# A change to a kernel

A Trainium2 kernel in Tile for eight cores. Each change is traced through the code before it is run; then its result is given, and at the end why.

## The inputs

From the reference program:

~~~python
D_MODEL = 2048
BATCH = 1
SEQ = 256
DEPTH = 2
HEAD_DIM = 128
MIX_WIDTH = D_MODEL
N_HEADS_A = MIX_WIDTH // (2 * HEAD_DIM)
N_HEADS_B = MIX_WIDTH // (2 * HEAD_DIM)
N_HEADS_C = MIX_WIDTH // HEAD_DIM
N_KV_C = N_HEADS_C // 4
GRID_W = 64
NA_ROW_WIN = 8
NA_COL_WIN = 16
DILATED_BRANCHES = ((128, 1), (512, 4), (2048, 16))
C_RADIUS = 128
BAND_BLOCK = 128
D_FF = 4 * D_MODEL
NORM_EPS = 1e-6
NEG_INF = -1e30
kernel_name = "hybrid_natten_dilated_swa_encoder"
_drawn_inputs = setup_float32
def setup_float32(seed: int = 0) -> dict:
    key = jax.random.key(0)
    ks = jax.random.split(key, 13)
    n_even = (DEPTH + 1) // 2
    n_odd = DEPTH // 2
    d = D_MODEL
    w_even_in = 3 * (N_HEADS_A + N_HEADS_B) * HEAD_DIM
    w_odd_in = (N_HEADS_C + 2 * N_KV_C) * HEAD_DIM
    f32 = jnp.float32
    return {
        'x': jax.random.normal(ks[0], (BATCH, SEQ, d), f32),
        'attn_norm': 1.0 + 0.02 * jax.random.normal(ks[1], (DEPTH, d), f32),
        'mlp_norm': 1.0 + 0.02 * jax.random.normal(ks[2], (DEPTH, d), f32),
        'w_mlp_in': jax.random.normal(ks[3], (DEPTH, d, D_FF), f32) * d ** -0.5,
        'w_mlp_out': jax.random.normal(ks[4], (DEPTH, D_FF, d), f32) * D_FF ** -0.5,
        'even_w_in': jax.random.normal(ks[5], (n_even, d, w_even_in), f32) * d ** -0.5,
        'even_rpb': 0.5 * jax.random.normal(ks[6], (n_even, N_HEADS_A, 2 * NA_ROW_WIN - 1, 2 * NA_COL_WIN - 1), f32),
        'even_w_out': jax.random.normal(ks[7], (n_even, MIX_WIDTH, d), f32) * MIX_WIDTH ** -0.5,
        'odd_w_qkv': jax.random.normal(ks[8], (n_odd, d, w_odd_in), f32) * d ** -0.5,
        'odd_sink': jax.random.normal(ks[9], (n_odd, N_HEADS_C), f32),
        'odd_w_out': jax.random.normal(ks[10], (n_odd, MIX_WIDTH, d), f32) * MIX_WIDTH ** -0.5,
        'final_norm': 1.0 + 0.02 * jax.random.normal(ks[11], (d,), f32),
    }
def setup_float32(seed=0):
    import zlib
    import numpy as np
    out = dict(_drawn_inputs(seed))
    spreads = {}
    factors = {'attn_norm': 5.169, 'odd_sink': 2.797, 'final_norm': 2.896}
    for name, (base, spread) in spreads.items():
        noise = np.random.default_rng([zlib.crc32(name.encode()), seed]).standard_normal(out[name].shape)
        drawn = base * np.exp(spread * noise) if base else spread * noise
        out[name] = __import__('jax').numpy.asarray(drawn.astype(out[name].dtype))
    for name, factor in factors.items():
        out[name] = (out[name] * factor).astype(out[name].dtype)
    return out
def setup_inputs():
    return {k: jnp.asarray(v).astype(jnp.bfloat16) for k, v in setup_float32(0).items()}
~~~

## The kernel

This version passes the check below. Parts that the changes do not touch are left out, as marked.

~~~python
import numpy as np
import ml_dtypes
import concourse.bass as bass
from concourse import mybir
AF = mybir.ActivationFunctionType
ALU = mybir.AluOpType
AX = mybir.AxisListType
BF = mybir.dt.bfloat16
F32 = mybir.dt.float32
HF = mybir.dt.float16
XS = 2.0 ** -5
DEPTH = 4
ET = mybir.EngineType
P = 128
T = 256
D = 2048
GROUPS = [list(range(8))]
ALL = ("core_a", "core_b", "hbm")
SCALE = 128.0 ** -0.5
EPS = 1e-6
NEG = -1e30
def input_shard_spec():
# ... lines 23 to 31 left out
def _tables():
    p = np.arange(P)
    k = np.arange(T)
    q = p[:, None, None] + 128 * np.arange(2)[None, :, None]
    dist = np.abs(q - k[None, None, :]).astype(np.float32)
    ident = np.eye(P, dtype=np.float32)
    flip = np.zeros((P, P), np.float32)
    flip[64 * (p // 64) + 63 - p % 64, p] = 1.0
    blk = (p[:, None] // 8 == p[None, :] // 8).astype(np.float32)
    far = np.where(dist <= 128, dist, np.float32(3e32))
    cb = np.concatenate(
        [ident, flip, dist.reshape(P, 512), far.reshape(P, 512), blk], axis=1
    ).astype(ml_dtypes.bfloat16)
    count = (
        (dist <= 64).astype(np.float32)
        + (q % 4 == k[None, None, :] % 4)
        + (q % 16 == k[None, None, :] % 16)
    )
    dil = np.where(count > 0, np.log(np.maximum(count, 1.0)), NEG).astype(np.float32)
    cq, ck = q % 64, k[None, None, :] % 64
    cs = np.clip(cq - 8, 0, 48)
    nat = np.where((ck >= cs) & (ck < cs + 16), 0.0, NEG).astype(np.float32)
    e = np.stack([nat.reshape(P, 512), dil.reshape(P, 512)])
    pc = np.zeros((8, 8), np.float32)
    for r in range(8):
        for j in range(2):
            if r >= 4:
                pc[r, j] = -(2.0 ** -(2 * (r - 4) + j + 1.0))
            pc[r, 2 + j] = -(2.0 ** (-8.0 * (2 * r + j + 1) / 16))
        pc[r, 4] = 1.0 if r < 4 else 0.0
    return cb, e, pc
def kernel(tc, ins, outs):
    nc = tc.nc
    with (
# ... lines 66 to 72 left out
def _body(tc, nc, ins, outs, wp, cp, bp, tp, pp):
    PE, DVE, ACT, POOL, SP = nc.tensor, nc.vector, nc.scalar, nc.gpsimd, nc.sync
    cb_np, e_np, pc_np = _tables()
    cb_d = nc.inline_tensor(cb_np, name="cbt")
    e_d = nc.inline_tensor(e_np, name="ebt")
    pc_d = nc.inline_tensor(pc_np, name="pct")
    def mm(out, lhsT, rhs, start, stop):
        return PE.matmul(out, lhsT=lhsT, rhs=rhs, start=start, stop=stop, skip_group_check=True)
    def big(name, dt=HF):
        return bp.tile([P, 8, T], dt, name=name, tag="big", bufs=12)
    def acc(name, dt=F32, shape=(P, 2, T)):
        return pp.tile(list(shape), dt, name=name, tag="acc", bufs=4)
    def mis(name, dt=F32, shape=(P, 2, T)):
        return pp.tile(list(shape), dt, name=name, tag="mis", bufs=4)
# ... lines 87 to 90 left out
    hold = []
    def after(inst, other):
        tc.add_manual_dep(
            inst.ins, other.ins.name, mybir.DependencyInfo(mybir.DependencyClass.Sync, mybir.DependencyReason.DATA)
        )
    def wdma(out, in_):
        i = SP.dma_start(out=out, in_=in_)
        while hold:
            after(i, hold.pop())
        if len(chain) >= DEPTH:
            after(i, chain[-DEPTH])
        chain.append(i)
    with tc.manual_schedule(engines={ET.PE, ET.DVE, ET.Activation, ET.Pool, ET.SP}):
        cb = cp.tile([P, 1408], BF, name="cb")
        x_sb = [big("x_sb0", BF), big("x_sb1", BF)]
        xv = [t[:].rearrange("p a b -> p (a b)") for t in x_sb]
        g_raw = cp.tile([22, P], BF, name="g_raw")
        warm = cp.tile([P, 1], F32, name="warm")
        DVE.memset(warm[:], 0.0)
        zero = cp.tile([P, T], BF, name="zero")
        DVE.memset(zero[:], 0.0)
        def spin(n, pool=acc):
            ps = pool("spin", F32, (P, T))
            for _ in range(n):
                mm(ps[:], zero[:, 0:P], zero[:], True, True)
        spin(15)
        def load_x(h, t, eng):
            eng.dma_start(
                out=xv[t][:, h * 1024 : h * 1024 + 1024], in_=x_d[t * P : (t + 1) * P, h * 1024 : h * 1024 + 1024]
            )
# ... lines 121 to 123 left out
        ACT.dma_start(out=g_raw[0:16, :], in_=ins["attn_norm"][0].rearrange("(c p) -> c p", p=P))
        pid = nc.partition_id()
        ACT.activation(warm[:], warm[:], AF.Exp)
        wa0 = wp.tile([P, 16, 768], BF, name="wa0", tag="wa", bufs=1)
        wv = win_d.rearrange("(c p) f -> p c f", p=P)
        def load_win(seg, lo, hi):
            SP.dma_start(
                wa0[:, lo:hi, seg * 256 : seg * 256 + 256],
                wv[:, lo:hi, bass.ds((pid % 4) * 256 + seg * 1024, 256)],
            )
        e_sb = cp.tile([P, 512], F32, name="e_sb")
        for lo in range(0, 16, 2):
            if lo == 14:
                SP.dma_start(out=cb[:, 128:768], in_=cb_d[:, 128:768])
                SP.dma_start(out=e_sb[:], in_=e_d[bass.ds(pid // 4, 1)].rearrange("o p f -> (o p) f"))
            load_win(0, lo, lo + 2)
            load_win(1, lo, lo + 2)
            if lo == 2:
                load_x(1, 0, SP)
                load_x(1, 1, SP)
        for lo in range(0, 16, 4):
            load_win(2, lo, lo + 4)
        xsl = cp.tile([P, 2, 256], BF, name="xsl")
        g_own = cp.tile([6, P], BF, name="g_own")
        SP.dma_start(
            out=g_own[0:2, :],
            in_=ins["attn_norm"][1, bass.ds(pid * 256, 256)].rearrange("(c p) -> c p", p=P),
        )
        SP.dma_start(out=g_own[2:6, :], in_=ins["mlp_norm"].rearrange("l (c p) -> (l c) p", p=P))
        pc = cp.tile([P, 8], F32, name="pc")
        POOL.dma_start(out=pc[:], in_=pc_d[bass.ds(pid, 1), :].to_broadcast([P, 8]))
        ident, flip, blk8 = cb[:, 0:128], cb[:, 128:256], cb[:, 1280:1408]
        def load_wo(t, src, lo=0, hi=4):
            v = src.rearrange("(c p) n -> p c n", p=P)
            for i in range(lo, hi):
                wdma(t[:, 4 * i : 4 * i + 4, :], v[:, 4 * i : 4 * i + 4, :])
        def wo_tile(name):
            return wp.tile([P, 16, 256], BF, name=name, tag="wo", bufs=1)
        def load_w1(l, lo=0, hi=16):
            order = [*range(0, 16, 2), *range(1, 16, 2)][lo:hi]
            for c in order:
                w1[l][c] = wp.tile([P, 1024], BF, name=f"w1_{l}_{c}", tag="w1", bufs=16)
                wdma(w1[l][c][:], ins["w_mlp_in"][l, c * P : (c + 1) * P, :])
        def load_w2(l, lo=0, hi=8):
            r = []
            for c in range(lo, hi):
                t = wp.tile([P, 2048], BF, name=f"w2_{l}_{c}", tag="w2", bufs=8)
                for h in range(2):
                    wdma(
                        t[:, h * 1024 : h * 1024 + 1024],
                        ins["w_mlp_out"][l, c * P : (c + 1) * P, h * 1024 : h * 1024 + 1024],
                    )
                r.append(t)
            return r
# ... lines 178 to 182 left out
        identf = cp.tile([P, P], F32, name="identf")
        identh = cp.tile([P, P], HF, name="identh")
        identx = cp.tile([P, P], HF, name="identx")
        onesf = cp.tile([P, P], F32, name="onesf")
        blkf = cp.tile([P, P], F32, name="blkf")
        onesb = cp.tile([P, 1], BF, name="onesb")
        epsb = cp.tile([P, 1], F32, name="epsb")
        POOL.memset(epsb[:], EPS)
        mhalf = cp.tile([P, 2], F32, name="mhalf")
# ... lines 192 to 197 left out
        gt = cp.tile([P, 22], F32, name="gt")
        ssq0 = tp.tile([P, 2, 2], F32, name="ssq0")
        xg0 = [big("xg0a"), big("xg0b")]
        junk = [tp.tile([P, D], BF, name=f"junk{t}", tag="rs", bufs=2) for t in range(2)]
        qk = [mis("qk0"), mis("qk1")]
        def qk_mm(c, h):
            xc = xg0[c // 8][:, c % 8, :]
            for s in range(2):
                mm(
                    qk[h][:, s, :], wa0[:, c, s * 256 + h * P : s * 256 + (h + 1) * P], xc,
                    c == 0 and s == 0, c == 15,
                )
# ... lines 210 to 216 left out
        for grp in range(8):
# ... lines 218 to 235 left out
            if grp % 2 == 0:
                DVE.tensor_tensor(
                    dst, ps[:], gt[:, grp * 2 : grp * 2 + 2].unsqueeze(2).to_broadcast([P, 2, T]), op=ALU.mult
                )
            else:
                for i in range(2):
                    c = grp * 2 + i
                    ACT.activation(dst[:, i, :], ps[:, i, :], AF.Copy, scale=gt[:, c : c + 1])
        hk = cp.tile([P, 2, 6, 64], BF, name="hk")
        rpb_t = ins["even_rpb"]
        for s in range(2):
            for h in range(2):
                i = POOL.dma_start(
                    out=hk[64 * s : 64 * s + 64, h, :, :],
                    in_=bass.AP(
                        rpb_t, (pid % 4) * 930 + (h * 465 + (5 - s) * 31 - 48), [[1, 64], [31, 6], [1, 64]]
                    ),
                )
# ... lines 254 to 256 left out
        ssq = tp.tile([P, 2], F32, name="ssq")
        DVE.tensor_tensor(ssq[:], ssq0[:, 0], ssq0[:, 1], op=ALU.add)
        ALLT, T0, T1 = slice(0, T), slice(0, P), slice(P, T)
        TS_ = (T0, T1)
        def rstd_of(ssq, name, n=2, sc=XS * XS):
            v = tp.tile([P, n], F32, name=name + "_v", tag="rv", bufs=2)
            DVE.tensor_scalar(v[:], ssq, sc / D, sc * EPS, op0=ALU.mult, op1=ALU.add)
            r = tp.tile([P, n], F32, name=name, tag="rstd", bufs=2)
            POOL.tensor_tensor(r[:], v[:], mhalf[:, 0:n], op=ALU.pow)
            return r
        def bcast_of(r, pool=mis):
            ps = pool("bc_ps", F32, (P, T))
            for t in range(2):
                mm(ps[:, t * P : (t + 1) * P], r[:, t : t + 1].to_broadcast([P, P]), identf[:], t == 0, t == 1)
            return ps
        def prescale(g):
            for j in range(2):
                POOL.tensor_scalar(xgo[:, j, :], xo[:, j, :], g[:, j : j + 1], None, op0=ALU.mult)
        class Attention:
            def __init__(self, q_ps, k_ps, v_ps, rb, r, kshare, B, use_sink, ps, ps2, bias=None):
                self.__dict__.update(locals())
                self.qT = tp.tile([P, 2, T], HF, name="qT", tag="qT", bufs=1)
                self.kT = tp.tile([P, 2, T], HF, name="kT", tag="kT", bufs=1)
                self.vS = tp.tile([P, 2, 2, P], HF, name="vS", tag="vS", bufs=1)
# ... lines 281 to 283 left out
                self.ss = [tp.tile([P, 2, T + 4], F32, name="ss", tag="ss", bufs=2) for _ in range(2)]
# ... lines 285 to 288 left out
            def q(self, h, ts=ALLT):
                DVE.scalar_tensor_tensor(
                    self.qT[:, h, ts], self.q_ps(h, ts), SCALE, self.rb[:, ts], op0=ALU.mult, op1=ALU.mult
                )
            def k(self, h, ts=ALLT):
                DVE.tensor_tensor(self.kT[:, h, ts], self.k_ps(h, ts), self.rb[:, ts], op=ALU.mult)
            def scores(self, h):
                self.s_ps[h] = self.ps("s_ps")
                kk = self.kT[:, 0 if self.kshare else h, :]
                for qt in range(2):
                    if self.bias is not None:
                        mm(self.s_ps[h][:, qt, :], flip, self.bias(h, qt), qt == 0, False)
                    mm(
                        self.s_ps[h][:, qt, :], self.qT[:, h, qt * P : (qt + 1) * P], kk,
                        qt == 0 and self.bias is None, True,
                    )
            def v(self, h, t, eng=None):
                if eng is DVE:
                    DVE.tensor_scalar(self.vS[:, h, t, :], self.v_ps(h, t), self.r[t], None, op0=ALU.mult)
                else:
                    ACT.activation(self.vS[:, h, t, :], self.v_ps(h, t), AF.Copy, scale=self.r[t])
            def start(self):
                for n in ("nm", "den", "rd"):
                    setattr(self, n, [tp.tile([P, 2], F32, name=n, tag=n, bufs=2) for _ in range(2)])
                self.pe = [tp.tile([P, 2, T + 4], HF, name="pe", tag="pe", bufs=2) for _ in range(2)]
                self.pn = [tp.tile([P, 2, T], HF, name="pn", tag="pn", bufs=2) for _ in range(2)]
                self.pt = [tp.tile([P, 2, 2, P], HF, name="pt", tag="pt", bufs=2) for _ in range(2)]
            def low(self, h, qt):
                DVE.tensor_tensor_reduce(
                    out=self.ss[h][:, qt, 0:T], in0=self.s_ps[h][:, qt, :], in1=self.B[:, h, qt, :],
                    scale=-1.0, scalar=nsink[:, h : h + 1] if self.use_sink else 3.0e38,
                    op0=ALU.add, op1=ALU.min, accum_out=self.nm[h][:, qt : qt + 1],
                )
            def exp(self, h, qt):
                ACT.activation(
                    self.pe[h][:, qt, 0 : self.n], self.ss[h][:, qt, 0 : self.n], AF.Exp,
                    bias=self.nm[h][:, qt : qt + 1], scale=-1.0, accum_out=self.den[h][:, qt : qt + 1],
                )
            def norm(self, h, qt):
                rd = self.rd[h][:, qt : qt + 1]
                DVE.reciprocal(rd, self.den[h][:, qt : qt + 1])
                DVE.tensor_scalar(self.pn[h][:, qt, :], self.pe[h][:, qt, 0:T], rd, None, op0=ALU.mult)
            def turn_mm(self, h, qts):
                ps = self.ps2("pt_ps", HF, (P, len(qts), 2, P))
                for i, qt in enumerate(qts):
                    for kt in range(2):
                        PE.transpose(ps[:, i, kt, :], self.pn[h][:, qt, kt * P : (kt + 1) * P], identh[:])
                return ps
            def turn(self, h, qts, ps=None):
                ps = ps or self.turn_mm(h, qts)
                DVE.tensor_copy(self.pt[h][:, qts[0] : qts[0] + len(qts)], ps[:])
            def out(self, h, qt, cc, dst, sem):
                vh = 0 if self.kshare else h
                o_ps = self.ps2("o_ps", F32, (P, P))
                for kt in range(2):
                    mm(o_ps[:], self.vS[:, vh, kt, :], self.pt[h][:, qt, kt, :], kt == 0, kt == 1)
                os_ = tp.tile([P, P], HF, name="os", tag="os", bufs=4)
                i = ACT.activation(os_[:], o_ps[:], AF.Copy)
                gather(cc, dst[:, :, TS_[qt]], os_[:], sem)
                return i
        def gather(cc, dst, src, sem):
            inc = cc.remote_dma_broadcast_einops(dst, src, remote_sem=sem, repeat="R p f -> S p R f")
            cc.wait_inc(sem, inc, acquire=[dst])
        def exchange(cc, dst, src, sem):
            inc = cc.remote_dma_broadcast_einops(dst, src, remote_sem=sem, rearrange="R p S f -> S p R f")
            cc.wait_inc(sem, inc, acquire=[dst])
        def publish(cc, y_ps, j, ts, g, dst, sem, sq):
            n = ts.stop - ts.start
            pay = tp.tile([P, n], HF, name="pay", tag="pay", bufs=3, padded_shape=[P, T])
            i = DVE.scalar_tensor_tensor(pay[:], y_ps, g[:, j : j + 1], xgo[:, j, ts], op0=ALU.mult, op1=ALU.add)
            gather(cc, dst[j][:, :, ts], pay[:], sem)
            DVE.tensor_tensor(xo[:, j, ts], y_ps, xo[:, j, ts], op=ALU.add)
            ACT.activation(sq[:, j, ts], xo[:, j, ts], AF.Square)
            return i
        st_copy = []
        def stat_half(sq, t):
            st_ps = mis("st_ps", F32, (P, 1))
            for j in range(2):
                mm(st_ps[:], sq[:, j, TS_[t]], onesb[:], j == 0, j == 1)
            st = tp.tile([P, 1], F32, name="sth", tag="sth", bufs=2)
            st_copy.append(DVE.tensor_copy(st[:], st_ps[:]))
            return st
        def rstd_half(rs, t, r):
            sg = tp.tile([P, 1], F32, name="sgh", tag="sgh", bufs=2)
            DVE.tensor_reduce(sg[:], rs[:].rearrange("p r t -> p t r"), axis=AX.X, op=ALU.add)
            v = tp.tile([P, 1], F32, name="rvh", tag="rvh", bufs=2)
            DVE.tensor_scalar(v[:], sg[:], XS * XS / D, XS * XS * EPS, op0=ALU.mult, op1=ALU.add)
            POOL.tensor_tensor(r[t][:], v[:], mhalf[:, 0:1], op=ALU.pow)
        def row_half(t, r, rb):
            ps = mis("bch_ps", F32, (P, P))
            mm(ps[:], r[t][:].to_broadcast([P, P]), identf[:], True, True)
            ACT.activation(rb[:, TS_[t]], ps[:], AF.Copy)
        def stat_sums(sq):
# ... lines 382 to 387 left out
            st = tp.tile([P, 2], F32, name="st", tag="st", bufs=2)
            st_copy.append(DVE.tensor_copy(st[:], st_ps[:]))
            return st
        def stat_total(rs):
            sg = tp.tile([P, 2], F32, name="sg", tag="sg", bufs=2)
            DVE.tensor_reduce(sg[:], rs[:].rearrange("p r t -> p t r"), axis=AX.X, op=ALU.add)
            return sg
        def reduce_parts(rr, name, ts=slice(0, T)):
            ps = mis(name, F32, (P, ts.stop - ts.start))
            for r in range(8):
                mm(ps[:], ident, rr[:, r, ts], r == 0, r == 7)
            return ps
        def tree(rr, ts):
            n = ts.stop - ts.start
            l1 = tp.tile([P, 4, n], BF, name="tr1", tag="tr1", bufs=1, padded_shape=[P, 4, T])
            l2 = tp.tile([P, 2, n], F32, name="tr2", tag="tr2", bufs=1, padded_shape=[P, 2, T])
            l3 = tp.tile([P, n], F32, name="tr3", tag="tr3", bufs=1, padded_shape=[P, T])
            DVE.tensor_tensor(l1[:], rr[:, 0:4, ts], rr[:, 4:8, ts], op=ALU.add)
            DVE.tensor_tensor(l2[:], l1[:, 0:2], l1[:, 2:4], op=ALU.add)
            DVE.tensor_tensor(l3[:], l2[:, 0], l2[:, 1], op=ALU.add)
            return l3
        def wout_phase(cc, ow, wo, g, dst, sems, sq):
            y = [[mis("y00", F32, (P, P)), mis("y01", F32, (P, P))], mis("y1", F32, (P, 2, P))]
            def part(half, j, t):
                for i in range(8):
                    mm(
                        y[0][t][:] if j == 0 else y[1][:, t, :], wo[:, 2 * i + half, j * P : (j + 1) * P],
                        ow[half][:, i, TS_[t]], half == 0 and i == 0 and (j == 0 or t == 0), half == 1 and i == 7,
                    )
            for t in range(2):
                for j in range(2):
                    part(0, j, t)
            pays = []
            for t in range(2):
                part(1, 0, t)
                pays.append(publish(cc, y[0][t][:], 0, TS_[t], g, dst, sems[t], sq))
            for t in range(2):
                part(1, 1, t)
            publish(cc, y[1][:].rearrange("p t f -> p (t f)"), 1, ALLT, g, dst, sems[2], sq)
            return pays
        def act_fn(u, aT, b):
            r = tp.tile([P, 2, T], HF, name="rel", tag="rel", bufs=2)
            ACT.activation(r[:], u[:], AF.Relu)
            DVE.tensor_tensor(aT[:, 2 * b : 2 * b + 2, :], r[:], r[:], op=ALU.mult)
        def mlp_in(cc, l, xr, sq, statdst, statsem, mid=lambda: None):
            w = w1[l]
            u = [acc(f"u{b}") for b in range(4)]
            aT = tp.tile([P, 8, T], BF, name="aT", tag="aT", bufs=1)
            for lo in (0, 4):
                for ts in TS_:
                    for i in range(lo, lo + 4):
                        for m in range(8):
                            mm(
                                u[m // 2][:, m % 2, ts], w[2 * i][:, m * P : (m + 1) * P], xr[0][:, i, ts],
                                i == 0 and ts is T0 and m % 2 == 0, False,
                            )
            st = stat_sums(sq)
            gather(cc, statdst[:], st[:], statsem)
            mid()
            rl = None
            for ms in ((0, 1, 2, 3), (4, 5), (6, 7)):
                for i in range(8):
                    for m in ms:
                        mm(u[m // 2][:, m % 2, :], w[2 * i + 1][:, m * P : (m + 1) * P], xr[1][:, i, :], False, i == 7)
                for b in range(ms[0] // 2, ms[-1] // 2 + 1):
                    act_fn(u[b], aT, b)
                if ms[0] == 0:
                    rl = rstd_of(stat_total(statdst)[:], "rl")
            return aT, rl
        o0 = [big("o0a"), big("o0b")]
        xa = [big("xa0"), big("xa1")]
        sa = cp.tile([P, 8, 2], F32, name="sa")
        rr = [big("rr0", BF), big("rr1", BF)]
        xb = [big("xb0"), big("xb1")]
        sb = [cp.tile([P, 8, 1], F32, name=f"sb{t}") for t in range(2)]
        with tc.collective(
            replica_groups=GROUPS, sems=18,
            shared_outs=[t[:] for t in (*o0, *xa, *rr, *xb)] + [sa[:], sb[0][:], sb[1][:]],
        ) as cc:
            S = cc.sems
            vA = [[mis("vA0", F32, (P, P)), mis("vA0", F32, (P, P))]]
            def v_mm(h, lo, hi):
                if lo == 0 and h == 1:
                    vA.append([acc("vA1", F32, (P, P)), acc("vA1", F32, (P, P))])
                for c in range(lo, hi):
                    xc = xg0[c // 8][:, c % 8, :]
                    for t in range(2):
                        mm(
                            vA[h][t][:], xc[:, t * P : (t + 1) * P], wa0[:, c, 512 + h * P : 512 + (h + 1) * P],
                            c == 0, c == 15,
                        )
            B0 = tp.tile([P, 2, 2, T], F32, name="B0", tag="B", bufs=1)
            for c in range(4, 12):
                for h in range(2):
                    qk_mm(c, h)
            r0 = rstd_of(ssq[:], "r0")
            for t in range(2):
                POOL.tensor_copy(xsl[:, t, :], xv[t][:, bass.ds(pid * 256, 256)])
            bps = bcast_of(r0, acc)
            rb = tp.tile([P, T], F32, name="rb", tag="rb", bufs=1)
            ACT.activation(rb[:], bps[:], AF.Copy)
            b0v = B0[:].rearrange("p h q k -> p h (q k)")
            hkv = hk[:].rearrange("p h a b -> p (h a b)")
            POOL.tensor_scalar(hkv, hkv, pc[:, 4:5], None, op0=ALU.mult)
            def bias0(h):
                DVE.scalar_tensor_tensor(
                    b0v[:, h, :], cb[:, 256:768], pc[:, h : h + 1], e_sb[:], op0=ALU.mult, op1=ALU.add
                )
            for c in range(12, 14):
                for h in range(2):
# ... lines 498 to 501 left out
            at = Attention(
                lambda h, ts: qk[h][:, 0, ts], lambda h, ts: qk[h][:, 1, ts], lambda h, t: vA[h][t][:],
                rb, [r0[:, t : t + 1] for t in range(2)], False, B0, False, acc, mis,
                lambda h, qt: hk[:, h, 2 - 2 * qt : 6 - 2 * qt, :].rearrange("p a b -> p (a b)"),
# ... lines 506 to 540 left out
            xo = cp.tile([P, 2, T], F32, name="xo")
# ... lines 542 to 544 left out
            xgo = cp.tile([P, 2, T], F32, name="xgo")
            prescale(g_mlp[0])
            sq = tp.tile([P, 2, T], BF, name="sq", tag="sq", bufs=1)
            ev = wout_phase(cc, o0, wo0, g_mlp[0], xa, S[2:5], sq)
            hold.append(ev[0])
            load_w1(0, 5, 6)
            hold.append(ev[1])
            load_w1(0, 6, 16)
            w2[0] = load_w2(0)
            sink = cp.tile([P, 2], BF, name="sink")
            gf = cp.tile([P, 256], BF, name="gf")
            nsink = cp.tile([P, 2], F32, name="nsink")
            B1 = tp.tile([P, 2, 2, T], F32, name="B1", tag="B", bufs=1)
            b1v = B1[:].rearrange("p h q k -> p h (q k)")
            aT, rl = mlp_in(cc, 0, xa, sq, sa, S[5])
            prescale(g_att1)
            wa1 = wp.tile([P, 16, 512], BF, name="wa1", tag="wa", bufs=1, padded_shape=[P, 16, 768])
            qv = qkv_d.rearrange("(c p) n -> p c n", p=P)
            qv = qv.rearrange("p (i two) n -> p i two n", two=2)
            wq = wa1[:].rearrange("p (i two) n -> p i two n", two=2)
            def load_qkv(half, i, seg):
                lo, n, off = ((0, 256, pid * 256), (256, 128, (pid // 2) * 128 + 2048), (384, 128, (pid // 2) * 128 + 2560))[seg]
                cs = slice(4 * i, 4 * i + 4)
                return wdma(wq[:, cs, half, lo : lo + n], qv[:, cs, half, bass.ds(off, n)])
            for seg in (1, 0, 2):
                for i in range(2):
                    load_qkv(0, i, seg)
                if seg == 1:
                    wdma(cb[:, 768:1408], cb_d[:, 768:1408])
                    wdma(sink[:], ins["odd_sink"][0:1, :].to_broadcast([P, 2]))
            for h in range(2):
                POOL.tensor_scalar(b1v[:, h, :], cb[:, 768:1280], pc[:, 2 + h : 3 + h], None, op0=ALU.mult)
            POOL.tensor_scalar(nsink[:], sink[:], -1.0, None, op0=ALU.mult)
            POOL.tensor_copy(blkf[:], blk8)
            wo1 = wo_tile("wo1")
            sd = [tp.tile([P, 8, T], BF, name=f"sd{j}", tag="rs", bufs=2) for j in range(2)]
            w = w2[0]
            def down(ps, s, m, ts, ks):
                for k in ks:
                    mm(ps[:, s, :], w[k][:, m * P : (m + 1) * P], aT[:, k, ts], k == 0 and s == 0, k == 7)
            def put(ps, j, lo, hi, ts):
                n = ts.stop - ts.start
                return DVE.tensor_tensor(
                    sd[j][:, lo:hi, ts], ps, r2b[:, ts].unsqueeze(1).to_broadcast([P, hi - lo, n]), op=ALU.mult
                )
            pa = [acc(f"dn{b}") for b in range(4)]
            r2b = tp.tile([P, T], F32, name="r2b", tag="r2b", bufs=1)
            def down0(k, b):
                for i in range(2):
                    down(pa[b], i, 2 * (2 * b + i), ALLT, (k,))
# ... lines 595 to 606 left out
            sq = tp.tile([P, 2, T], BF, name="sq", tag="sq", bufs=1)
            def down_late(ts, groups, sem, scaled):
                for lo, hi in groups:
                    ps = acc("dnt", F32, (P, 4, P))
                    for m in range(lo, hi):
                        down(ps, m - lo, 2 * m + 1, ts, range(8))
                    if scaled:
                        i = put(ps[:, 0 : hi - lo, :], 1, lo, hi, ts)
                    else:
                        i = ACT.activation(sd[1][:, lo:hi, ts], ps[:, 0 : hi - lo, :], AF.Copy)
                exchange(cc, rr[1][:, :, ts], sd[1][:, :, ts], sem)
                return i
            hold.append(down_late(T0, ((0, 4), (4, 8)), S[7], False))
            load_qkv(1, 0, 0)
            rp0 = tree(rr[0], ALLT)
            publish(cc, rp0[:, T0], 0, T0, g_att1, xb, S[9], sq)
            hold.append(publish(cc, rp0[:, T1], 0, T1, g_att1, xb, S[17], sq))
            load_qkv(1, 1, 0)
            hold.append(down_late(T1, ((0, 4), (4, 6), (6, 8)), S[8], True))
            load_qkv(1, 0, 2)
            rp1 = tree(rr[1], T0)
            DVE.tensor_tensor(rp1[:], rp1[:], r2b[:, T0], op=ALU.mult)
            hold.append(publish(cc, rp1[:], 1, T0, g_att1, xb, S[10], sq))
            kq = [acc(f"kq1_{t}", F32, (P, 2, P)) for t in range(2)]
            vv, qq = acc("vv1", F32, (P, 2, P)), acc("qq1", F32, (P, 2, P))
            def qkv1(which, half, ts):
                xr = xb[half]
                for t in ts:
                    for i in range(8):
                        c = 2 * i + half
                        st, sp = half == 0 and i == 0, half == 1 and i == 7
                        if which == 3:
                            mm(vv[:, t, :], xr[:, i, TS_[t]], wa1[:, c, 384:512], st and t == 0, sp)
                        else:
                            mm(
                                qq[:, t, :] if which == 1 else kq[t][:, which // 2, :],
                                wa1[:, c, which * P : (which + 1) * P], xr[:, i, TS_[t]],
                                st and (which == 2 or which == 1 and t == 0), sp,
                            )
            r1 = [tp.tile([P, 1], F32, name=f"r1_{t}", tag="r1", bufs=2) for t in range(2)]
            rb = tp.tile([P, T], F32, name="rb1", tag="rb", bufs=1)
            for t in range(2):
                for wh in (2, 0):
                    qkv1(wh, 0, (t,))
            rp2 = reduce_parts(rr[1], "red2", T1)
            publish(cc, rp2[:], 1, T1, g_att1, xb, S[11], sq)
            qkv1(3, 0, (0,))
            st = stat_half(sq, 0)
            gather(cc, sb[0][:], st[:], S[12])
            qkv1(3, 0, (1,))
            st = stat_half(sq, 1)
            gather(cc, sb[1][:], st[:], S[16])
            hold.append(st_copy[-1])
            load_qkv(1, 1, 2)
            load_wo(wo1, ins["odd_w_out"][0])
            load_w1(1, 0, 5)
            for wh in (2, 0):
                qkv1(wh, 1, (0,))
            qkv1(1, 0, (0, 1))
            rstd_half(sb[0], 0, r1)
            row_half(0, r1, rb)
            rstd_half(sb[1], 1, r1)
            qkv1(2, 1, (1,))
            row_half(1, r1, rb)
            qkv1(0, 1, (1,))
        o1 = [big("o1a"), big("o1b")]
        xc_ = [big("xc0"), big("xc1")]
        fr = [big("fr0", BF), big("fr1", BF)]
        fo = [big("fo0", BF), big("fo1", BF)]
        sc = cp.tile([P, 8, 2], F32, name="sc")
        rs_in = cp.tile([P, 2, 256], HF, name="rs_in")
        with tc.collective(
            replica_groups=GROUPS, sems=21,
            shared_outs=[t[:] for t in (*o1, *xc_, *fr, *fo)] + [sc[:], rs_in[:]],
        ) as cc:
            S = cc.sems
            at = Attention(
                lambda h, ts: qq[:, ts.start // P, :] if h else kq[ts.start // P][:, 0, :], lambda h, ts: kq[ts.start // P][:, 1, :], lambda h, t: vv[:, t, :], rb, [r[:] for r in r1], True, B1, True, mis, mis
            )
            at.k(0, T0), at.q(0, T0)
            at.k(0, T1), at.q(0, T1)
            qkv1(1, 1, (0,))
            at.scores(0)
            qkv1(1, 1, (1,))
            at.low(0, 0), at.exp(0, 0)
            at.low(0, 1), at.exp(0, 1)
            at.q(1, T0), at.q(1, T1)
            qkv1(3, 1, (0, 1))
            at.scores(1)
            at.norm(0, 0)
            pt0 = at.turn_mm(0, (0,))
            at.norm(0, 1)
            pt1 = at.turn_mm(0, (1,))
            at.v(0, 0), at.v(0, 1)
            at.low(1, 0), at.exp(1, 0)
            at.turn(0, (0,), pt0)
            ev = [at.out(0, 0, cc, o1[0], S[19])]
            at.low(1, 1), at.exp(1, 1)
            at.turn(0, (1,), pt1)
            ev.append(at.out(0, 1, cc, o1[0], S[20]))
            spin(4)
            at.norm(1, 0)
            at.turn(1, (0,))
            spin(2)
            ev.append(at.out(1, 0, cc, o1[1], S[0]))
            at.norm(1, 1)
            at.turn(1, (1,))
            spin(2)
            ev.append(at.out(1, 1, cc, o1[1], S[1]))
            hold.append(ev[1])
            load_w1(1, 5, 6)
            hold.append(ev[3])
            load_w1(1, 6, 8)
            prescale(g_mlp[1])
            sq = tp.tile([P, 2, T], BF, name="sq", tag="sq", bufs=1)
            hold.append(wout_phase(cc, o1, wo1, g_mlp[1], xc_, S[2:5], sq)[1])
            load_w1(1, 8, 16)
            w2[1] = load_w2(1)
            wdma(gf[:], bass.AP(ins["final_norm"], 0, [[0, 16], [256, 8], [1, 256]]))
            xt = cp.tile([P, 2, 256], HF, name="xt")
            def residual():
                xt_ps = mis("xres_ps")
                for t in range(2):
                    for j in range(2):
                        PE.transpose(xt_ps[:, t, j * P : (j + 1) * P], xo[:, j, t * P : (t + 1) * P], identf[:])
                DVE.tensor_scalar(xt[:], xt_ps[:], XS, None, op0=ALU.mult)
            ACT.activation(warm[:], warm[:], AF.Sqrt)
            aT, rl = mlp_in(cc, 1, xc_, sq, sc, S[5], residual)
            r2 = tp.tile([P, 2], F32, name="r2", tag="r2", bufs=1)
            DVE.tensor_tensor(r2[:], rl[:], rl[:], op=ALU.mult)
            for t in range(2):
                inc = cc.remote_dma_broadcast_einops(
                    rs_in[:, t, :], xt[:, t, :], remote_sem=S[6 + t], rearrange="R (S t) e -> S (t R) e", sizes={"S": 8}
                )
                cc.wait_inc(S[6 + t], inc, acquire=[rs_in[:, t, :]])
            snd = [tp.tile([P, 4, 512], BF, name=f"fsnd{t}", tag="rs", bufs=2) for t in range(2)]
# ... lines 743 to 749 left out
            def last(t, n, pre=None):
# ... lines 751 to 765 left out
                cc.wait_inc(s, inc, acquire=[frv[t][:, n]])
                return i
            def gain(t, lo, hi):
                if lo == 0:
                    fin[t] = mis("fin", F32, (P, 4, 64))
                    mm(fin[t][:].rearrange("p n e -> p (n e)"), identx[:], rs_in[:, t, :], True, False)
                for r in range(8):
                    mm(fin[t][:, lo:hi, :], ident, frv[t][:, lo:hi, r, :], False, r == 7)
            sm = tp.tile([P, 256], F32, name="sm", tag="sm", bufs=1)
            def gain0(n):
                DVE.tensor_reduce(
                    sm[:, 64 * n : 64 * n + 64], frv[0][:, n].rearrange("p r e -> p e r"), axis=AX.X, op=ALU.add
                )
                if n == 3:
                    fin[0] = tp.tile([P, 4, 64], F32, name="xf0", tag="xf0", bufs=1)
                    DVE.scalar_tensor_tensor(
                        fin[0][:].rearrange("p n e -> p (n e)"), rs_in[:, 0, :], 1.0 / XS, sm[:],
                        op0=ALU.mult, op1=ALU.add,
                    )
                    square(0, 0, 4)
            def square(t, lo, hi):
                if lo == 0:
                    sfs[t] = tp.tile([P, 2], F32, name="sf", tag="sf", bufs=2)
                j2 = tp.tile([P, 4, 64], F32, name="j2", tag="j2", bufs=1)
                ACT.activation(
                    j2[:, lo:hi, :], fin[t][:, lo:hi, :], AF.Square, accum_out=sfs[t][:, (lo > 0) : (lo > 0) + 1]
                )
            def finish(t, parts):
                xf = fin[t][:].rearrange("p n e -> p (n e)")
                tot = mis("tot", F32, (P, 1))
                for i in range(parts):
                    mm(tot[:], blkf[:], sfs[t][:, i : i + 1], i == 0, i == parts - 1)
                rms = tp.tile([P, 1], F32, name="rms", tag="rms", bufs=2)
                ACT.activation(rms[:], tot[:], AF.Sqrt, scale=1.0 / D, bias=epsb[:])
                rf = tp.tile([P, 1], F32, name="rf", tag="rf", bufs=2)
                DVE.reciprocal(rf[:], rms[:])
                ob = tp.tile([P, 256], BF, name="ob", tag="ob", bufs=2)
# ... lines 803 to 843 left out
~~~

## The check

Each version is built for the chip and then run in the instruction-level simulator with its race detector on. The run must end, and the outputs must be finite and agree with the reference within bounds. A version can fail by a data race, a semaphore race, a deadlock, NaN or inf, wrong values, a read of memory that it has not written, or a refusal by the build. The simulator fills memory that was never written with NaN and refuses most reads of bytes that still belong to an earlier tile. Tile gives a tile its slot at its first write; tiles of one tag take their slots in the order in which the code first writes them, while other ready work may be reordered; a deadlock over slots is found when the kernel is built.

## Change 1, to the kernel above

~~~diff
--- before.py
+++ after.py
@@ -38,10 +38,7 @@
     flip = np.zeros((P, P), np.float32)
     flip[64 * (p // 64) + 63 - p % 64, p] = 1.0
     blk = (p[:, None] // 8 == p[None, :] // 8).astype(np.float32)
-    far = np.where(dist <= 128, dist, np.float32(3e32))
-    cb = np.concatenate(
-        [ident, flip, dist.reshape(P, 512), far.reshape(P, 512), blk], axis=1
-    ).astype(ml_dtypes.bfloat16)
+    cb = np.concatenate([ident, flip, blk], axis=1).astype(ml_dtypes.bfloat16)
     count = (
         (dist <= 64).astype(np.float32)
         + (q % 4 == k[None, None, :] % 4)
@@ -51,7 +48,7 @@
     cq, ck = q % 64, k[None, None, :] % 64
     cs = np.clip(cq - 8, 0, 48)
     nat = np.where((ck >= cs) & (ck < cs + 16), 0.0, NEG).astype(np.float32)
-    e = np.stack([nat.reshape(P, 512), dil.reshape(P, 512)])
+    e = np.stack([nat.reshape(P, 512), dil.reshape(P, 512)]).astype(ml_dtypes.bfloat16)
     pc = np.zeros((8, 8), np.float32)
     for r in range(8):
         for j in range(2):
@@ -101,7 +98,7 @@
             after(i, chain[-DEPTH])
         chain.append(i)
     with tc.manual_schedule(engines={ET.PE, ET.DVE, ET.Activation, ET.Pool, ET.SP}):
-        cb = cp.tile([P, 1408], BF, name="cb")
+        cb = cp.tile([P, 384], BF, name="cb")
         x_sb = [big("x_sb0", BF), big("x_sb1", BF)]
         xv = [t[:].rearrange("p a b -> p (a b)") for t in x_sb]
         g_raw = cp.tile([22, P], BF, name="g_raw")
@@ -131,10 +128,10 @@
                 wa0[:, lo:hi, seg * 256 : seg * 256 + 256],
                 wv[:, lo:hi, bass.ds((pid % 4) * 256 + seg * 1024, 256)],
             )
-        e_sb = cp.tile([P, 512], F32, name="e_sb")
+        e_sb = cp.tile([P, 512], BF, name="e_sb")
         for lo in range(0, 16, 2):
             if lo == 14:
-                SP.dma_start(out=cb[:, 128:768], in_=cb_d[:, 128:768])
+                SP.dma_start(out=cb[:, 128:384], in_=cb_d[:, 128:384])
                 SP.dma_start(out=e_sb[:], in_=e_d[bass.ds(pid // 4, 1)].rearrange("o p f -> (o p) f"))
             load_win(0, lo, lo + 2)
             load_win(1, lo, lo + 2)
@@ -152,7 +149,7 @@
         SP.dma_start(out=g_own[2:6, :], in_=ins["mlp_norm"].rearrange("l (c p) -> (l c) p", p=P))
         pc = cp.tile([P, 8], F32, name="pc")
         POOL.dma_start(out=pc[:], in_=pc_d[bass.ds(pid, 1), :].to_broadcast([P, 8]))
-        ident, flip, blk8 = cb[:, 0:128], cb[:, 128:256], cb[:, 1280:1408]
+        ident, flip, blk8 = cb[:, 0:128], cb[:, 128:256], cb[:, 256:384]
         def load_wo(t, src, lo=0, hi=4):
             v = src.rearrange("(c p) n -> p c n", p=P)
             for i in range(lo, hi):
@@ -241,6 +238,10 @@
                 for i in range(2):
                     c = grp * 2 + i
                     ACT.activation(dst[:, i, :], ps[:, i, :], AF.Copy, scale=gt[:, c : c + 1])
+        B0 = tp.tile([P, 2, 2, T], F32, name="B0", tag="B", bufs=1)
+        dist = cp.tile([P, 512], BF, name="dist")
+        far = cp.tile([P, 512], BF, name="far")
+        POOL.iota(B0[:, 0], [[P, 2], [-1, T]], base=0, channel_multiplier=1, allow_small_or_imprecise_dtypes=True)
         hk = cp.tile([P, 2, 6, 64], BF, name="hk")
         rpb_t = ins["even_rpb"]
         for s in range(2):
@@ -459,10 +460,11 @@
         sa = cp.tile([P, 8, 2], F32, name="sa")
         rr = [big("rr0", BF), big("rr1", BF)]
         xb = [big("xb0"), big("xb1")]
+        kv = [tp.tile([P, 8, P], HF, name=f"kv{t}", tag=f"kv{t}", bufs=1) for t in range(2)]
         sb = [cp.tile([P, 8, 1], F32, name=f"sb{t}") for t in range(2)]
         with tc.collective(
-            replica_groups=GROUPS, sems=18,
-            shared_outs=[t[:] for t in (*o0, *xa, *rr, *xb)] + [sa[:], sb[0][:], sb[1][:]],
+            replica_groups=GROUPS, sems=20,
+            shared_outs=[t[:] for t in (*o0, *xa, *rr, *xb)] + [sa[:], sb[0][:], sb[1][:], kv[0][:], kv[1][:]],
         ) as cc:
             S = cc.sems
             vA = [[mis("vA0", F32, (P, P)), mis("vA0", F32, (P, P))]]
@@ -476,11 +478,12 @@
                             vA[h][t][:], xc[:, t * P : (t + 1) * P], wa0[:, c, 512 + h * P : 512 + (h + 1) * P],
                             c == 0, c == 15,
                         )
-            B0 = tp.tile([P, 2, 2, T], F32, name="B0", tag="B", bufs=1)
             for c in range(4, 12):
                 for h in range(2):
                     qk_mm(c, h)
             r0 = rstd_of(ssq[:], "r0")
+            delta = B0[:, 0].rearrange("p q k -> p (q k)")
+            DVE.scalar_tensor_tensor(dist[:], delta, -1.0, delta, op0=ALU.mult, op1=ALU.max)
             for t in range(2):
                 POOL.tensor_copy(xsl[:, t, :], xv[t][:, bass.ds(pid * 256, 256)])
             bps = bcast_of(r0, acc)
@@ -491,7 +494,7 @@
             POOL.tensor_scalar(hkv, hkv, pc[:, 4:5], None, op0=ALU.mult)
             def bias0(h):
                 DVE.scalar_tensor_tensor(
-                    b0v[:, h, :], cb[:, 256:768], pc[:, h : h + 1], e_sb[:], op0=ALU.mult, op1=ALU.add
+                    b0v[:, h, :], dist[:], pc[:, h : h + 1], e_sb[:], op0=ALU.mult, op1=ALU.add
                 )
             for c in range(12, 14):
                 for h in range(2):
@@ -556,27 +559,28 @@
             nsink = cp.tile([P, 2], F32, name="nsink")
             B1 = tp.tile([P, 2, 2, T], F32, name="B1", tag="B", bufs=1)
             b1v = B1[:].rearrange("p h q k -> p h (q k)")
+            POOL.tensor_scalar(far[:], dist[:], 128.0, 3e32, op0=ALU.is_gt, op1=ALU.mult)
+            POOL.tensor_tensor(far[:], far[:], dist[:], op=ALU.add)
+            POOL.tensor_copy(blkf[:], blk8)
             aT, rl = mlp_in(cc, 0, xa, sq, sa, S[5])
             prescale(g_att1)
-            wa1 = wp.tile([P, 16, 512], BF, name="wa1", tag="wa", bufs=1, padded_shape=[P, 16, 768])
+            wa1 = wp.tile([P, 16, 384], BF, name="wa1", tag="wa", bufs=1, padded_shape=[P, 16, 768])
             qv = qkv_d.rearrange("(c p) n -> p c n", p=P)
             qv = qv.rearrange("p (i two) n -> p i two n", two=2)
             wq = wa1[:].rearrange("p (i two) n -> p i two n", two=2)
             def load_qkv(half, i, seg):
-                lo, n, off = ((0, 256, pid * 256), (256, 128, (pid // 2) * 128 + 2048), (384, 128, (pid // 2) * 128 + 2560))[seg]
+                lo, n, off = ((0, 256, pid * 256), (256, 128, (pid // 2) * 128 + (pid % 2) * 512 + 2048))[seg]
                 cs = slice(4 * i, 4 * i + 4)
                 return wdma(wq[:, cs, half, lo : lo + n], qv[:, cs, half, bass.ds(off, n)])
-            for seg in (1, 0, 2):
+            for seg in (1, 0):
                 for i in range(2):
                     load_qkv(0, i, seg)
-                if seg == 1:
-                    wdma(cb[:, 768:1408], cb_d[:, 768:1408])
-                    wdma(sink[:], ins["odd_sink"][0:1, :].to_broadcast([P, 2]))
+            wdma(sink[:], ins["odd_sink"][0:1, :].to_broadcast([P, 2]))
             for h in range(2):
-                POOL.tensor_scalar(b1v[:, h, :], cb[:, 768:1280], pc[:, 2 + h : 3 + h], None, op0=ALU.mult)
+                POOL.tensor_scalar(b1v[:, h, :], far[:], pc[:, 2 + h : 3 + h], None, op0=ALU.mult)
             POOL.tensor_scalar(nsink[:], sink[:], -1.0, None, op0=ALU.mult)
-            POOL.tensor_copy(blkf[:], blk8)
             wo1 = wo_tile("wo1")
+            load_wo(wo1, ins["odd_w_out"][0], 0, 2)
             sd = [tp.tile([P, 8, T], BF, name=f"sd{j}", tag="rs", bufs=2) for j in range(2)]
             w = w2[0]
             def down(ps, s, m, ts, ks):
@@ -623,52 +627,50 @@
             hold.append(publish(cc, rp0[:, T1], 0, T1, g_att1, xb, S[17], sq))
             load_qkv(1, 1, 0)
             hold.append(down_late(T1, ((0, 4), (4, 6), (6, 8)), S[8], True))
-            load_qkv(1, 0, 2)
+            load_wo(wo1, ins["odd_w_out"][0], 2, 3)
             rp1 = tree(rr[1], T0)
             DVE.tensor_tensor(rp1[:], rp1[:], r2b[:, T0], op=ALU.mult)
-            hold.append(publish(cc, rp1[:], 1, T0, g_att1, xb, S[10], sq))
-            kq = [acc(f"kq1_{t}", F32, (P, 2, P)) for t in range(2)]
-            vv, qq = acc("vv1", F32, (P, 2, P)), acc("qq1", F32, (P, 2, P))
+            publish(cc, rp1[:], 1, T0, g_att1, xb, S[10], sq)
+            zz = [acc(f"zz{t}", F32, (P, P)) for t in range(2)]
+            qq = [acc(f"qq{h}", F32, (P, 2, P)) for h in range(2)]
             def qkv1(which, half, ts):
                 xr = xb[half]
                 for t in ts:
                     for i in range(8):
                         c = 2 * i + half
                         st, sp = half == 0 and i == 0, half == 1 and i == 7
-                        if which == 3:
-                            mm(vv[:, t, :], xr[:, i, TS_[t]], wa1[:, c, 384:512], st and t == 0, sp)
-                        else:
-                            mm(
-                                qq[:, t, :] if which == 1 else kq[t][:, which // 2, :],
-                                wa1[:, c, which * P : (which + 1) * P], xr[:, i, TS_[t]],
-                                st and (which == 2 or which == 1 and t == 0), sp,
-                            )
+                        mm(
+                            zz[t][:] if which == 2 else qq[which][:, t, :], wa1[:, c, which * P : (which + 1) * P],
+                            xr[:, i, TS_[t]], st and (which == 2 or t == 0), sp,
+                        )
             r1 = [tp.tile([P, 1], F32, name=f"r1_{t}", tag="r1", bufs=2) for t in range(2)]
             rb = tp.tile([P, T], F32, name="rb1", tag="rb", bufs=1)
-            for t in range(2):
-                for wh in (2, 0):
-                    qkv1(wh, 0, (t,))
+            for wh in (2, 0):
+                qkv1(wh, 0, (0, 1))
             rp2 = reduce_parts(rr[1], "red2", T1)
             publish(cc, rp2[:], 1, T1, g_att1, xb, S[11], sq)
-            qkv1(3, 0, (0,))
+            qkv1(1, 0, (0,))
             st = stat_half(sq, 0)
             gather(cc, sb[0][:], st[:], S[12])
-            qkv1(3, 0, (1,))
+            qkv1(1, 0, (1,))
             st = stat_half(sq, 1)
-            gather(cc, sb[1][:], st[:], S[16])
-            hold.append(st_copy[-1])
-            load_qkv(1, 1, 2)
-            load_wo(wo1, ins["odd_w_out"][0])
-            load_w1(1, 0, 5)
-            for wh in (2, 0):
-                qkv1(wh, 1, (0,))
-            qkv1(1, 0, (0, 1))
+            for t in range(2):
+                qkv1(2, 1, (t,))
+                zs = tp.tile([P, P], HF, name="zs", tag="os", bufs=4)
+                zc = ACT.activation(zs[:], zz[t][:], AF.Copy)
+                if t == 0:
+                    gather(cc, sb[1][:], st[:], S[16])
+                gather(cc, kv[t][:], zs[:], S[18 + t])
+            hold.append(zc)
+            load_wo(wo1, ins["odd_w_out"][0], 3, 4)
+            load_w1(1, 0, 3)
             rstd_half(sb[0], 0, r1)
+            rstd_half(sb[1], 1, r1)
+            qkv1(0, 1, (0,))
             row_half(0, r1, rb)
-            rstd_half(sb[1], 1, r1)
-            qkv1(2, 1, (1,))
+            qkv1(0, 1, (1,))
             row_half(1, r1, rb)
-            qkv1(0, 1, (1,))
+            qkv1(1, 1, (0, 1))
         o1 = [big("o1a"), big("o1b")]
         xc_ = [big("xc0"), big("xc1")]
         fr = [big("fr0", BF), big("fr1", BF)]
@@ -680,47 +682,58 @@
             shared_outs=[t[:] for t in (*o1, *xc_, *fr, *fo)] + [sc[:], rs_in[:]],
         ) as cc:
             S = cc.sems
+            def slot(t, i):
+                return kv[t][:, bass.ds((pid // 2) * 2 + i, 1), :].rearrange("p o f -> p (o f)")
+            vt_ps = []
             at = Attention(
-                lambda h, ts: qq[:, ts.start // P, :] if h else kq[ts.start // P][:, 0, :], lambda h, ts: kq[ts.start // P][:, 1, :], lambda h, t: vv[:, t, :], rb, [r[:] for r in r1], True, B1, True, mis, mis
+                lambda h, ts: qq[h][:, ts.start // P, :], lambda h, ts: slot(ts.start // P, 0),
+                lambda h, t: vt_ps[0][:, t, :], rb, [r[:] for r in r1], True, B1, True, mis, mis,
             )
-            at.k(0, T0), at.q(0, T0)
-            at.k(0, T1), at.q(0, T1)
-            qkv1(1, 1, (0,))
+            vT = tp.tile([P, 2, P], HF, name="vT", tag="vT", bufs=1)
+            at.q(0, T0), at.q(0, T1)
+            at.k(0, T0)
+            at.q(1, T0), at.q(1, T1)
+            at.k(0, T1)
+            for t in range(2):
+                ACT.activation(vT[:, t, :], slot(t, 1), AF.Copy)
+            spin(4)
             at.scores(0)
-            qkv1(1, 1, (1,))
+            at.scores(1)
+            vt_ps.append(mis("vt_ps", HF, (P, 2, P)))
+            for t in range(2):
+                PE.transpose(vt_ps[0][:, t, :], vT[:, t, :], identh[:])
             at.low(0, 0), at.exp(0, 0)
             at.low(0, 1), at.exp(0, 1)
-            at.q(1, T0), at.q(1, T1)
-            qkv1(3, 1, (0, 1))
-            at.scores(1)
             at.norm(0, 0)
+            spin(5)
+            at.low(1, 0)
             pt0 = at.turn_mm(0, (0,))
+            at.v(0, 0), at.v(0, 1)
+            at.exp(1, 0)
             at.norm(0, 1)
             pt1 = at.turn_mm(0, (1,))
-            at.v(0, 0), at.v(0, 1)
-            at.low(1, 0), at.exp(1, 0)
             at.turn(0, (0,), pt0)
             ev = [at.out(0, 0, cc, o1[0], S[19])]
             at.low(1, 1), at.exp(1, 1)
             at.turn(0, (1,), pt1)
             ev.append(at.out(0, 1, cc, o1[0], S[20]))
-            spin(4)
+            spin(2)
             at.norm(1, 0)
             at.turn(1, (0,))
-            spin(2)
+            spin(1)
             ev.append(at.out(1, 0, cc, o1[1], S[0]))
             at.norm(1, 1)
             at.turn(1, (1,))
             spin(2)
             ev.append(at.out(1, 1, cc, o1[1], S[1]))
             hold.append(ev[1])
-            load_w1(1, 5, 6)
+            load_w1(1, 3, 4)
             hold.append(ev[3])
-            load_w1(1, 6, 8)
+            load_w1(1, 4, 6)
             prescale(g_mlp[1])
             sq = tp.tile([P, 2, T], BF, name="sq", tag="sq", bufs=1)
             hold.append(wout_phase(cc, o1, wo1, g_mlp[1], xc_, S[2:5], sq)[1])
-            load_w1(1, 8, 16)
+            load_w1(1, 6, 16)
             w2[1] = load_w2(1)
             wdma(gf[:], bass.AP(ins["final_norm"], 0, [[0, 16], [256, 8], [1, 256]]))
             xt = cp.tile([P, 2, 256], HF, name="xt")
~~~

### Trace

1. Hunks in order.
 - `_tables`: `cb` shrinks to ident, flip, blk (384 columns), and `e` becomes bf16.
 - Tiles `cb` [P,384] and `e_sb` BF, with a new load range and a new `blk8` slice.
 - `B0` moves up, with new `dist`, `far` and a POOL `iota`.
 - `kv0`/`kv1` are added, `sems=20`, and both join `shared_outs`.
 - `dist` is computed on DVE and read by `bias0`.
 - `far` and `blkf` are built before `mlp_in`. `wa1` has 384 columns, seg 1 gets a new offset, and the `wo1` load is split.
 - PSUM `zz`/`qq` replace `kq`/`vv`/`qq`. `zs` uses tag "os", with gathers on S[18] and S[19].
 - Second attention: `slot`, `vT`, `vt_ps`, new order and spins, new `load_w1` ranges.

2. Is every `cb` column still written before use? `cb_d[:, 128:384]` fills flip and blk. The load of columns 0:128 is among the lines left out. `blk8 = cb[:, 256:384]` matches the concatenation order. The old load of 768:1408 is gone along with its readers. `e_d` and `e_sb` are both bf16, so the SP DMA does not cast; the Trainium skill allows a cast only from GpSimd. -1e30 fits bf16, and log 3 moves by about 0.3 percent.

3. Does iota rebuild the distance? `[[P, 2], [-1, T]]` with multiplier 1 gives p + 128*qt - k. For p=0, qt=0, k=255 it is -255; for p=127, qt=1, k=0 it is 255. `max(-delta, delta)` is |q-k|, at most 255, exact in bf16. Both DVE inputs start at partition 0. `bias0` overwrites B0[:,0] only after the DVE read of `delta`, in program order with a tracked dependency.

4. Is `far` equal to the old table? `is_gt 128` then `mult 3e32` gives 0 or 3e32; adding `dist` gives dist or 3e32. At dist=128 the result is 128, as `dist <= 128` gave before. Slopes down to 2^-8 leave about -1.2e30, finite. All operands are SBUF, so POOL may run it. `B1` waits for B0's slot, whose readers are in the first attention. Nothing in that chain needs B1.

5. Which columns does each rank compute? The offset is `(pid // 2) * 128 + (pid % 2) * 512 + 2048`. Rank 0 gets 2048 (K head 0), rank 1 gets 2560 (V head 0), rank 7 gets 384+512+2048 = 2944 (V head 3, ending at 3072). Rank r owns query heads 2r and 2r+1, whose KV head is r//2. `slot(t, i)` reads block `(pid // 2) * 2 + i`: rank 5 reads 4 for K and 5 for V. The gather pattern places sender R in block R, so the indices agree.

6. Is seg 1 of half 1 loaded? Half 0 is loaded for segments 1 and 0 in the printed loop. Half 1 segment 0 is printed twice; half 1 segment 1 was not printed in the passing code either and belongs to lines left out (595 to 606). Both half-1 seg-2 loads were printed and are removed, so no printed caller keeps index 2.

7. PSUM starts. `zz[t]` has one bank each, start at half 0, i 0. `qq[h]` holds both t; start is set only at t=0, and t=1 finds the bits cleared by it. `qkv1(1, 0, (0,))` precedes `(1,)`. Coverage by hand: which=2 has half 0 t 0,1 and half 1 t 0,1; which=0 has the same, with half 1 split; which=1 has half 0 split, half 1 `(0, 1)`. Each sum has 16 matmuls.

8. Orientation. The stationary `wa1` slice gives output [feature, token], so K arrives as kT needs it, then `at.k` multiplies by `rb` along tokens. V arrives transposed; `vT` is turned by `PE.transpose` into `vt_ps`, HF in and HF out, and `at.v` applies `r[t]` per token partition. `vh = 0` under kshare matches the two `at.v(0, t)` calls.

9. Slot cycle? Tag "acc" holds zz0, zz1, qq0, qq1, four slots. The first `spin(4)` in the second block needs one; zz0 and zz1 are released by the ACT copies to `zs`, which are earlier. Tag "mis": s_ps0, s_ps1, vt_ps, pt0 fill four. pt1 needs s_ps0, released by `low(0, 1)`, earlier on DVE than `norm(0, 1)`. The first o_ps can take vt_ps's slot after the two `at.v`, whose ACT inputs are already produced. s_ps1 falls at `low(1, 1)`, before `norm(1, 0)`. No cycle appears.

10. Semaphores and remote data. S[18] and S[19] are the last two of 20, with one gather each. `sb[1]` still uses S[16]. Each rank issues both kv sends before it must itself read kv. `wait_inc(..., acquire=[dst])` orders the DVE `at.k` and ACT `vT` reads. kv is not written again, so no stale overwrite arises. `zs` waits for an "os" slot from the first attention's sends.

11. Weight queue. `load_w1` ranges 0-3, 3-4, 4-6, 6-16 cover 16 tiles; `load_wo` 0-2, 2-3, 3-4 covers four. wo1's early load waits for `wo0`, last read in `wout_phase`, and in `wdma` for the load `DEPTH` before it. `hold` entries `zc`, `ev[1]`, `ev[3]` do not depend on the loads behind them.

12. Does SBUF hold it? Weights: wa 24576, wo 8192, w1 32768, w2 32768; big 49152; subtotal 147456. Printed `cp` tiles come to about 17494 before. Printed larger `tp` tags: rs 8192, qT/kT/vS 3072, ss 4160, pe 2080, pn and pt 4096, os 1024, pay 1536, tr 5120, rel 2048, aT 4096, B 4096, six 1 KiB tags 6144, ob 1024, making 46688. That is 211638 before. The change: cb -2048, e_sb -1024, dist and far +2048, kv +4096, vT +512, net +3584, so 215222.

13. The Trainium skill's SBUF page gives about 208 KiB usable, 212992 bytes, out of 224 KiB active, 229376. The new sum passes the first and stays under the second. The old sum, with its small padded tiles (about 1 KiB) and left-out ones, already sits within a few hundred bytes of the first. The pool set-up and the budget actually applied are not printed, so this is a serious refusal risk, not a certain fault.

14. Weighing. Values, flags, slot order and semaphore indices all close on printed lines. The riskiest new access is the `slot` read of remotely written `kv`, closed by `cc.wait_inc(sem, inc, acquire=[dst])` in `gather`. The open risk is a refusal for space. The forecast leans to a pass, with refusal as the main alternative.

Verdict before the run: it passes the check (chance of passing: 60 in 100).

### Result

The version was refused by the build.

~~~text
ValueError: Not enough space for pool "t" with 51.09375 kb per partition, max_allocated=0 in MemoryType.SB. There was 47.59375 kb per partition left
Pool allocated at kernel.py:73
~~~

## Trying a fix

Steps 12 and 13 found this fault. Pool "t" needs 51.09375 kb against 47.59375 left, so it is 3.5 kb short. `kv` and `vT` add 4608 bytes, while `cb`, `e_sb`, `dist` and `far` return 1024. Tags whose tiles live at different times must share 3584 bytes.

~~~diff
--- before.py
+++ after.py
@@ -690,5 +690,5 @@
                 lambda h, t: vt_ps[0][:, t, :], rb, [r[:] for r in r1], True, B1, True, mis, mis,
             )
-            vT = tp.tile([P, 2, P], HF, name="vT", tag="vT", bufs=1)
+            vT = tp.tile([P, 2, P], HF, name="vT", tag="tr3", bufs=1, padded_shape=[P, 4, P])
             at.q(0, T0), at.q(0, T1)
             at.k(0, T0)
@@ -785,5 +785,5 @@
                 for r in range(8):
                     mm(fin[t][:, lo:hi, :], ident, frv[t][:, lo:hi, r, :], False, r == 7)
-            sm = tp.tile([P, 256], F32, name="sm", tag="sm", bufs=1)
+            sm = tp.tile([P, 256], F32, name="sm", tag="tr3", bufs=1)
             def gain0(n):
                 DVE.tensor_reduce(
@@ -791,5 +791,5 @@
                 )
                 if n == 3:
-                    fin[0] = tp.tile([P, 4, 64], F32, name="xf0", tag="xf0", bufs=1)
+                    fin[0] = tp.tile([P, 4, 64], F32, name="xf0", tag="tr2", bufs=1, padded_shape=[P, 8, 64])
                     DVE.scalar_tensor_tensor(
                         fin[0][:].rearrange("p n e -> p (n e)"), rs_in[:, 0, :], 1.0 / XS, sm[:],
@@ -800,5 +800,5 @@
                 if lo == 0:
                     sfs[t] = tp.tile([P, 2], F32, name="sf", tag="sf", bufs=2)
-                j2 = tp.tile([P, 4, 64], F32, name="j2", tag="j2", bufs=1)
+                j2 = tp.tile([P, 4, 64], F32, name="j2", tag="tr1", bufs=1, padded_shape=[P, 8, 64])
                 ACT.activation(
                     j2[:, lo:hi, :], fin[t][:, lo:hi, :], AF.Square, accum_out=sfs[t][:, (lo > 0) : (lo > 0) + 1]
~~~

Dropping the tags `vT`, `sm`, `xf0` and `j2` saves 512 + 3 * 1024 = 3584 bytes, so pool "t" needs exactly 47.59375 kb. The `tree` tiles are last read before `vT` is written, and `vT` is read before `sm` is. The padded shapes match the slots and extend only an outer dimension, so the flattened views hold. The fit has no spare byte, and a fault behind the refusal in the new attention order remains possible. Chance of passing: 77 in 100.

The patched version passed the check.

The run confirms that the request now fits; no run printed the new figures. The patched version was not run on a chip. The patch cures the fault for the check, and every part of the change stays. It gives up four slots of their own: `vT`, `sm`, `fin[0]` and `j2` now wait for the `tree` tiles' readers, and `sm` also for the readers of `vT`. That no left-out line uses these tags later was assumed. Building `far` inside `B1` could save another 1024 bytes.

## Why change 1 failed

Each tag holds its own slots for the life of its pool, so without `offset=` tiles under different tags of one pool never share bytes, even when their lifetimes do not meet. The 208 KiB of step 13 come from the Trainium skill's SBUF page, which subtracts the 16 KiB descriptor scratch. Before the change the growth was absent, and the old tags appear to have filled that space with nothing over (inferred: the earlier space figures are not printed).

On a chip. The build refuses this version, so no program exists and nothing reaches a chip.

The trace in hindsight. Step 13 went wrong with the right numbers in hand. Step 12's sums recount correctly, and their total is 2230 bytes above 212992, with the small tiles still to be added.

Step 13 saw this, but also set the sum against 229376, the active size, and called the refusal "a serious refusal risk, not a certain fault". It left open that the 16 KiB scratch might not be taken away, although the page it used subtracts it.

Its own remark, that the old sum "already sits within a few hundred bytes of the first", pointed the same way: a kernel so close to that figure looks fitted to it, and the added bytes could not go in. Step 14 named the refusal as the open risk but still leaned to a pass. The patched version keeps the other parts of the change and passes, so the refusal hid no second fault that the check finds.

To carry over. When a change adds tiles under new tags, add the growth to what all the pools already take per partition and hold the total against 208 KiB, not against the 224 KiB active size.
